# A change to a kernel

A Trainium2 kernel in Tile. Each change is traced through the code before it is run; then its result is given, and at the end why.

## The inputs

From the reference program:

~~~python
D_MODEL = 1024
BATCH = 1
SEQ = 1024
DEPTH = 1
HEAD_DIM = D_MODEL // 16
CONV_HEADS = 6
POOL_GROUPS = 4
SGU_HEADS = 6
CONV_W = CONV_HEADS * HEAD_DIM
POOL_W = POOL_GROUPS * HEAD_DIM
SGU_W = SGU_HEADS * HEAD_DIM
D_MIX = CONV_W + POOL_W + SGU_W
D_IN = 3 * CONV_W + POOL_W + 2 * SGU_W
CONV_K = 3
POOL_WINDOWS = (2, 4, 8, 16)
CHUNK = 128
N_EXPERTS = 32
N_GROUPS = 4
EXPERTS_PER_GROUP = N_EXPERTS // N_GROUPS
TOP_K = 2
D_FF = D_MODEL // 2
ROW_BLOCK = 128
ADA_CHUNKS = 6
DEEPNORM_ALPHA = (2 * DEPTH) ** 0.25
DEEPNORM_BETA = (8 * DEPTH) ** -0.25
LN_EPS = 1e-5
kernel_name = "hybrid_conv_pool_sgu_grouped_moe_deepnorm"
_drawn_inputs = setup_inputs
def setup_inputs(seed: int = 0) -> dict:
    key = jax.random.key(seed)
    ks = jax.random.split(key, 24)
    f32 = jnp.float32
    nrm = lambda k, shape, sc: jax.random.normal(k, shape, f32) * sc
    L, D = DEPTH, D_MODEL
    return {
        "x": nrm(ks[0], (BATCH, SEQ, D), 1.0),
        "c": nrm(ks[1], (BATCH, D), 1.0),
        "w_ada": nrm(ks[2], (L, D, ADA_CHUNKS * D), 0.5 * D ** -0.5),
        "b_ada": nrm(ks[3], (L, ADA_CHUNKS * D), 0.01),
        "w_in": nrm(ks[4], (L, D, D_IN), D ** -0.5),
        "conv_w": nrm(ks[5], (L, CONV_K, CONV_W), CONV_K ** -0.5),
        "conv_b": nrm(ks[6], (L, CONV_W), 0.01),
        "pool_w": nrm(ks[7], (L, POOL_GROUPS, HEAD_DIM, HEAD_DIM), HEAD_DIM ** -0.5),
        "pool_scale": 1.0 + nrm(ks[8], (L, POOL_W), 0.1),
        "sgu_ln_g": 1.0 + nrm(ks[9], (L, SGU_W), 0.01),
        "sgu_ln_b": nrm(ks[10], (L, SGU_W), 0.01),
        "sgu_w": nrm(ks[11], (L, SGU_HEADS, CHUNK, CHUNK), CHUNK ** -0.5),
        "sgu_b": 1.0 + nrm(ks[12], (L, SGU_HEADS, CHUNK), 0.01),
        "w_out": nrm(ks[13], (L, D_MIX, D), DEEPNORM_BETA * D_MIX ** -0.5),
        "ln1_g": 1.0 + nrm(ks[14], (L, D), 0.01),
        "ln1_b": nrm(ks[15], (L, D), 0.01),
        "w_router": nrm(ks[16], (D, N_EXPERTS), D ** -0.5),
        "b_router": nrm(ks[17], (N_EXPERTS,), 0.01),
        "w_gate": nrm(ks[18], (L, N_EXPERTS, D, D_FF), D ** -0.5),
        "w_up": nrm(ks[19], (L, N_EXPERTS, D, D_FF), D ** -0.5),
        "w_down": nrm(ks[20], (L, N_EXPERTS, D_FF, D), DEEPNORM_BETA * D_FF ** -0.5),
        "ln2_g": 1.0 + nrm(ks[21], (L, D), 0.01),
        "ln2_b": nrm(ks[22], (L, D), 0.01),
    }
def setup_inputs(seed=0):
    import zlib
    import numpy as np
    out = dict(_drawn_inputs(seed))
    spreads = {}
    factors = {'b_ada': 3.76,
     'conv_b': 23.793,
     'pool_scale': 6.601,
     'sgu_ln_g': 23.529,
     'sgu_ln_b': 37.513,
     'sgu_b': 25.058,
     'ln1_g': 4.267,
     'ln1_b': 4.443,
     'b_router': 5.821,
     'ln2_g': 170.983,
     'ln2_b': 172.814}
    for name, (base, spread) in spreads.items():
        noise = np.random.default_rng([zlib.crc32(name.encode()), seed]).standard_normal(out[name].shape)
        drawn = base * np.exp(spread * noise) if base else spread * noise
        out[name] = __import__('jax').numpy.asarray(drawn.astype(out[name].dtype))
    for name, factor in factors.items():
        out[name] = (out[name] * factor).astype(out[name].dtype)
    return out
~~~

## The kernel

This version passes the check below. Parts that the changes do not touch are left out, as marked.

~~~python
from contextlib import ExitStack
import concourse.bass as bass
import concourse.tile as tile
from concourse import mybir
from concourse._compat import with_exitstack
F32 = mybir.dt.float32
F32R = mybir.dt.float32r
BF = mybir.dt.bfloat16
I32 = mybir.dt.int32
U32 = mybir.dt.uint32
AF = mybir.ActivationFunctionType
OP = mybir.AluOpType
AX = mybir.AxisListType
PSUM = bass.MemoryType.PSUM
DRAM = bass.MemoryType.DRAM
P = 128
D = 1024
S = 1024
NT = S // P
KD = D // P
HD = 64
CW = 6 * HD
PW = 4 * HD
SW = 6 * HD
WINS = (2, 4, 8, 16)
NE = 32
NG = 4
EPG = NE // NG
FF = 512
KF = FF // P
ALPHA = 2.0 ** 0.25
EPS = 1e-5
NOTOK = 1 << 16
NOID = 2048
NR = 18
AHEAD, FADE = 9, 12
@with_exitstack
def hybrid_trunk(ctx: ExitStack, tc: tile.TileContext, x, c, w_ada, b_ada, w_in, conv_w, conv_b,
# ... lines 39 to 46 left out
    const = ctx.enter_context(tc.tile_pool(name="const", bufs=1))
    rp = ctx.enter_context(tc.tile_pool(name="rp", bufs=NR))
    qp = ctx.enter_context(tc.tile_pool(name="qp", bufs=12))
    sm = ctx.enter_context(tc.tile_pool(name="sm", bufs=2))
    zps = ctx.enter_context(tc.tile_pool(name="zps", bufs=3, space=PSUM))
    tps = ctx.enter_context(tc.tile_pool(name="tps", bufs=2, space=PSUM))
    dram = ctx.enter_context(tc.tile_pool(name="dram", bufs=1, space=DRAM))
    ctx.enter_context(tc.manual_schedule())
    def rt(shape, name, dt=F32):
        return rp.tile(shape, dt, tag="r", name=name)
    def qt(shape, name, dt=F32):
        return qp.tile(shape, dt, tag="q", name=name)
    def small(shape, name, dt=F32, bufs=2):
        return sm.tile(shape, dt, name=name, tag=name, bufs=bufs)
    def zp(name):
        return zps.tile([P, 2, 512], F32, tag="z", name=name)
    def tp(name):
        return tps.tile([P, 512], F32, tag="t", name=name)
    def flat(ps):
        return ps.rearrange("p a b -> p (a b)")
    def by_row(v, k):
        return v.rearrange("q (p k) -> q k p", k=k)
    def bcast(v, n):
        return bass.AP(tensor=v.tensor, offset=v.offset, ap=[[0, P], [1, n]])
# ... lines 71 to 73 left out
    def load_rows():
        for r0, v in ((0, b_ada[0:2 * D].rearrange("(b p) -> b p", p=P)), (16, conv_w.rearrange("j (b p) -> (j b) p", p=P)),
                      (25, conv_b.rearrange("(b p) -> b p", p=P)), (28, pool_scale.rearrange("(b p) -> b p", p=P)),
                      (30, sgu_ln_g[0].rearrange("(b p) -> b p", p=P)), (33, sgu_ln_b[0].rearrange("(b p) -> b p", p=P))):
            nc.scalar.dma_start(rows[r0:r0 + v.shape[0]], v)
# ... lines 79 to 81 left out
    ident = const.tile([P, P], F32, name="ident")
    nc.vector.tensor_scalar(ident, jp, 0.0, None, op0=OP.is_equal)
    upper = const.tile([P, P], BF, name="upper")
    nc.vector.tensor_scalar(upper, jp, 0.0, None, op0=OP.is_ge)
    before = const.tile([P, P], BF, name="before")
    nc.vector.tensor_scalar(before, jp, 0.0, None, op0=OP.is_gt)
    ones = const.tile([P, P], F32, name="ones")
    nc.vector.memset(ones, 1.0)
    ones_b = const.tile([P, P], BF, name="ones_b")
    nc.vector.memset(ones_b, 1.0)
    tid = const.tile([P, NT], I32, name="tid")
    nc.gpsimd.iota(tid, pattern=[[P, NT]], base=0, channel_multiplier=1)
    eid = const.tile([P, NE], F32, name="eid")
    nc.gpsimd.iota(eid, pattern=[[1, NE]], base=0, channel_multiplier=0,
                   allow_small_or_imprecise_dtypes=True)
    gkey = const.tile([P, NG], F32, name="gkey")
    nc.gpsimd.iota(gkey, pattern=[[-1, NG]], base=NG, channel_multiplier=0,
                   allow_small_or_imprecise_dtypes=True)
    rcnt = const.tile([P, 2, 16], F32, name="rcnt")
# ... lines 101 to 107 left out
    warm = const.tile([1, 1], F32, name="warm")
    eps = const.tile([P, 1], F32, name="eps")
# ... lines 110 to 112 left out
    cact = const.tile([P, KD], F32, name="cact")
    nc.scalar.activation(cact, ct_ps[:, :KD], AF.Silu)
    par = const.tile([P, 36], F32, name="par")
    def turn_rows():
        ps = tp("pt_ps")
        nc.tensor.transpose(ps[:, :36], rows, ident[:36, :36])
        nc.vector.tensor_copy(par, ps[:, :36])
        nc.vector.tensor_scalar(par[:, KD:2 * KD], par[:, KD:2 * KD], 1.0, None, op0=OP.add)
    pw = const.tile([P, 2, P], F32, name="pw")
    nc.gpsimd.memset(pw, 0.0)
    wr = const.tile([P, KD, NE], F32, name="wr")
    br = const.tile([P, NE], F32, name="br")
# ... lines 125 to 139 left out
    def turn_ws(sw_raw, g):
        ps = tp("ws_ps")
        for j in range(3):
            nc.tensor.transpose(ps[:, j * P:(j + 1) * P], sw_raw[:, 3 * g + j], ident)
        nc.vector.tensor_mul(wst[:, 3 * g:3 * g + 3], ps[:, :3 * P].rearrange("p (h t) -> p h t", t=P),
                             upper[:, None, :].to_broadcast([P, 3, P]))
    def gate_bias():
        ps = tp("gb_ps")
        for hd in range(6):
            h0 = HD * (hd % 2)
            nc.tensor.matmul(ps[h0:h0 + HD, hd // 2 * P:(hd // 2 + 1) * P], ones[:, 0:HD], wst[:, hd], start=True, stop=True)
        for j in range(3):
            nc.vector.scalar_tensor_tensor(bs[:, j], ps[:, j * P:(j + 1) * P], par[:, 33 + j:34 + j], bs[:, j],
                                           op0=OP.mult, op1=OP.add)
    table = dram.tile([(S + P) * NE, 2], I32, name="table")
    hrow = dram.tile([S, D], F32, name="hrow")
    acc_d = dram.tile([S, D], F32, name="acc_d")
    def clear_table():
        fill = qt([P, (S + P) * NE // P, 2], "fill", I32)
        nc.gpsimd.memset(fill[:, :, 0], NOTOK)
        nc.gpsimd.memset(fill[:, :, 1], 0)
        nc.gpsimd.dma_start(table.rearrange("(p j) w -> p (j w)", p=P), fill.rearrange("p j w -> p (j w)"))
    QC = D // 4
    cond = const.tile([P, 2, KD], F32, name="cond")
    xq, wq, ada_w = [], [], []
    def load_ada(g):
        for i in range(2):
            w = rt([P, 2, 4, QC], "ada_w")
            for h in range(2):
                c0 = h * D + g * QC
                nc.sync.dma_start(w[:, h], w_ada[4 * i * P:(4 * i + 4) * P, c0:c0 + QC].rearrange(
                    "(k p) c -> p k c", p=P))
            ada_w.append(w)
    def load_xq(g, half):
        if half == 0:
            xq.append(rt([P, 2, 4, QC], "x_q"))
        nc.sync.dma_start(xq[g][:, half], x[half * 512:half * 512 + 512, g * QC:(g + 1) * QC].rearrange(
            "(a p) c -> p a c", p=P))
    def load_wq(g):
        w = qt([P, 2, 3 * P], "w_q")
        nc.sync.dma_start(w, w_in[g * QC:(g + 1) * QC, V0:V0 + SW].rearrange("(k p) n -> p k n", p=P))
        wq.append(w)
    def make_cond(g):
        acc = qt([P, 2, QC], "acc0")
        for k in range(KD):
            w = ada_w[2 * g + k // 4][:, :, k % 4]
            if k == 0:
                nc.vector.tensor_scalar(acc, w, cact[:, 0:1], None, op0=OP.mult)
            else:
                nc.vector.scalar_tensor_tensor(acc, w, cact[:, k:k + 1], acc, op0=OP.mult, op1=OP.add)
            yield
# ... lines 191 to 206 left out
    def load_in(i):
        w = qt([P, KD, P], "w_in")
        c0 = order[i][2]
        nc.sync.dma_start(w, w_in[:, c0:c0 + P].rearrange("(k p) n -> p k n", p=P))
        return w
    def split_in(w):
        wh = qt([P, KD, P], "w_hi", F32R)
        nc.scalar.activation(wh, w, AF.Copy)
        wl = qt([P, KD, P], "w_lo", F32R)
        nc.vector.tensor_sub(wl, w, wh.bitcast(F32))
        return wh, wl
# ... lines 218 to 221 left out
    def load_quarter(g):
        load_ada(g)
        load_wq(g)
        load_xq(g, 0)
        load_xq(g, 1)
# ... lines 227 to 233 left out
    def make_h(half, k):
        ps = tp("xt_ps")
        for j in range(4):
            nc.tensor.transpose(ps[:, j * P:(j + 1) * P], xq[k // 2][:, half, j, k % 2 * P:(k % 2 + 1) * P], ident)
        hf = qt([P, 512], "hf")
        nc.scalar.activation(hf, ps, AF.Identity, scale=cond[:, 1, k:k + 1], bias=cond[:, 0, k:k + 1])
        o = (slice(None), k % 2, slice(half * 512, half * 512 + 512))
        nc.scalar.activation(hh[k // 2][o], hf, AF.Copy)
        nc.vector.tensor_sub(hl[k // 2][o], hf, hh[k // 2][o].bitcast(F32))
    def z_part(wh, wl, ps, k, h):
        rhh = hh[k // 2][:, k % 2, h * 512:(h + 1) * 512]
        rhl = hl[k // 2][:, k % 2, h * 512:(h + 1) * 512]
        nc.tensor.matmul(ps[:, h], wh, rhh, start=k == 0, stop=False)
        nc.tensor.matmul(ps[:, h], wh, rhl, start=False, stop=False)
        nc.tensor.matmul(ps[:, h], wl, rhh, start=False, stop=k == KD - 1)
    y = []
    def put_y(b, write):
        if not y:
            y.extend(rt([P, KD, 2 * P], f"y{i}") for i in range(4))
        for i in range(4):
            write(y[i][:, b], slice(2 * i * P, (2 * i + 2) * P))
    gc_sb, gb_sb, pool_in, mixed = {}, {}, {}, {}
    def conv(b, ps):
        pr = qt([P, S], "prod")
        nc.vector.tensor_mul(pr, ps, gc_sb[b])
        acc = qt([P, S], "conv")
        nc.scalar.activation(acc, pr, AF.Identity, scale=par[:, 22 + b:23 + b], bias=par[:, 25 + b:26 + b])
        for lag in (1, 2):
            q = 22 + b - 3 * lag
            nc.vector.scalar_tensor_tensor(acc[:, lag:], pr[:, :S - lag], par[:, q:q + 1], acc[:, lag:],
                                           op0=OP.mult, op1=OP.add)
        put_y(b, lambda o, sl: nc.vector.tensor_mul(o, acc[:, sl], gb_sb[b][:, sl]))
# ... lines 266 to 283 left out
    def pool_mix(b):
        ps = zp("pm_ps")
        for h in range(2):
            nc.tensor.matmul(ps[:, h], pw[:, b], pool_in[b][:, h * 512:(h + 1) * 512], start=True, stop=True)
        put_y(3 + b, lambda o, sl: nc.scalar.activation(o, flat(ps)[:, sl], AF.Copy, scale=par[:, 28 + b:29 + b]))
    vt, vn = {}, []
    v_mv = const.tile([P, NT, 2], F32, name="v_mv")
    def v_turn(t):
        ps = tp("v_ps")[:, :SW]
        for b in range(3):
            nc.tensor.transpose(ps[:, b * P:(b + 1) * P], vt[b][:, t * P:(t + 1) * P], ident)
        if t % 4 == 0:
            vn.append(rt([P, 4, SW], f"vn{t // 4}"))
        st = small([P, 6], "v_st")
        nc.vector.bn_stats(st, ps)
        nc.vector.bn_aggr(v_mv[:, t], st)
        nc.scalar.activation(vn[t // 4][:, t % 4], ps, AF.Copy)
    def v_norm(g):
        r = v_mv[:, 4 * g:4 * g + 4, 1]
        nc.scalar.activation(r, r, AF.Sqrt, bias=eps)
        nc.vector.reciprocal(r, r)
        for j in range(4):
            o, mv = vn[g][:, j], v_mv[:, 4 * g + j]
            nc.vector.tensor_scalar(o, o, mv[:, 0:1], mv[:, 1:2], op0=OP.subtract, op1=OP.mult)
    def sgu_mix(j):
        ps = zp("mix_ps")
        for n in range(NT):
            for h in range(2):
                hd = 2 * j + h
                nc.tensor.matmul(ps[h * HD:(h + 1) * HD, n // 4, (n % 4) * P:(n % 4 + 1) * P],
                                 vn[n // 4][:, n % 4, hd * HD:(hd + 1) * HD], wst[:, hd], start=True, stop=True)
        mixed[j] = qt([P, S], "mix")
        nc.vector.scalar_tensor_tensor(
            mixed[j].rearrange("p (n t) -> p n t", t=P), flat(ps).rearrange("p (n t) -> p n t", t=P),
            par[:, 30 + j:31 + j], bs[:, j:j + 1, :].to_broadcast([P, NT, P]), op0=OP.mult, op1=OP.add)
    g2row = const.tile([P, D], F32, name="g2row")
    later = {}
    def ada_rows(acc, i):
        ps = zp("ada_ps")
        for h in range(2):
            nc.tensor.matmul(ps[:, h], ones, acc[:, i * D + h * 512:i * D + (h + 1) * 512], start=True, stop=True)
        return flat(ps)
    def rest_of_ada():
        w = {}
        def load(i):
            if i < 2 * KD:
                j, k = 1 + i // KD, i % KD
                w[i] = rt([P, 2 * D], "ada_w")
                nc.sync.dma_start(w[i], w_ada[k * P:(k + 1) * P, j * 2 * D:(j + 1) * 2 * D])
        def begin(j):
            later[j] = rt([P, 2 * D], "ada_acc")
            nc.gpsimd.memset(later[j], 0.0)
            nc.gpsimd.dma_start(later[j][0:1], b_ada[None, j * 2 * D:(j + 1) * 2 * D])
# ... lines 337 to 348 left out
    def rows_first():
        later["g1"] = qt([P, D], "g1row")
        nc.scalar.activation(later["g1"], ada_rows(later[1], 0), AF.Copy)
        later["sh2"] = qt([P, D], "sh2")
        nc.scalar.activation(later["sh2"], ada_rows(later[1], 1), AF.Copy)
    def load_ln1():
        ln1 = later["ln1"] = rt([P, 2, D], "ln1")
        nc.gpsimd.dma_start(ln1[:, 0], bcast(ln1_g[0], D))
        nc.gpsimd.dma_start(ln1[:, 1], bcast(ln1_b[0], D))
    def rows_second():
        ln1 = later["ln1"]
        mod = later["mod"] = rt([P, 2, D], "mod")
        ps = ada_rows(later[2], 0)
        for h in range(2):
            nc.vector.scalar_tensor_tensor(mod[:, h], ps, 1.0, ln1[:, h], op0=OP.add, op1=OP.mult)
        nc.vector.tensor_add(mod[:, 1], mod[:, 1], later["sh2"])
        nc.scalar.activation(g2row, ada_rows(later[2], 1), AF.Copy)
        nc.scalar.activation(ln1, ln1, AF.Copy, scale=ALPHA)
    def finish(i, ps):
        kind, b, _ = order[i]
        if kind in ("gc", "gb", "v"):
            t = qt([P, S], kind)
            nc.scalar.activation(t, flat(ps), AF.Copy)
            {"gc": gc_sb, "gb": gb_sb, "v": vt}[kind][b] = t
        elif kind == "xc":
            conv(b, flat(ps))
        elif kind == "p":
            pool(b, flat(ps))
        else:
            put_y(5 + b, lambda o, sl: nc.vector.tensor_mul(o, flat(ps)[:, sl], mixed[b][:, sl]))
    ysp = {}
    def split_y(t, k0=0, k1=KD):
        if k0 == 0:
            ysp[t] = qt([P, KD, P], "y_hi", F32R), qt([P, KD, P], "y_lo", F32R)
        hi, lo = (v[:, k0:k1] for v in ysp[t])
        v = y[t // 2][:, k0:k1, t % 2 * P:(t % 2 + 1) * P]
        nc.scalar.activation(hi, v, AF.Copy)
        nc.vector.tensor_sub(lo, v, hi.bitcast(F32))
    woh, wol, wo_raw = [], [], []
    def load_wo(i):
        h, k = divmod(i, 4)
        w = qt([P, 2, 512], "wo_raw")
        nc.sync.dma_start(w, w_out[2 * k * P:(2 * k + 2) * P, h * 512:(h + 1) * 512].rearrange("(k p) n -> p k n", p=P))
        nc.vector.tensor_mul(w, w, later["g1"][:, None, h * 512:(h + 1) * 512].to_broadcast([P, 2, 512]))
        wo_raw.append(w)
    def split_wo(i):
        if i % 2 == 0:
            woh.append(rt([P, 4, 512], "woh", F32R))
            wol.append(rt([P, 4, 512], "wol", F32R))
        sl = slice(i % 2 * 2, i % 2 * 2 + 2)
        nc.scalar.activation(woh[-1][:, sl], wo_raw[i], AF.Copy)
        nc.vector.tensor_sub(wol[-1][:, sl], wo_raw[i], woh[-1][:, sl].bitcast(F32))
    zs3 = [zp("z_ps") for _ in range(3)]
    steps = [(h, k) for g in range(4) for h in range(2) for k in (2 * g, 2 * g + 1)]
    wq_split = {}
    def split_wq(g):
        hi, lo = qt([P, 2, 3 * P], "wq_hi", F32R), qt([P, 2, 3 * P], "wq_lo", F32R)
        nc.scalar.activation(hi, wq[g], AF.Copy)
        nc.vector.tensor_sub(lo, wq[g], hi.bitcast(F32))
        wq_split[g] = hi, lo
    def first_blocks(s):
        h, k = steps[s]
        hi, lo = wq_split[k // 2]
        for i in range(3):
            z_part(hi[:, k % 2, i * P:(i + 1) * P], lo[:, k % 2, i * P:(i + 1) * P], zs3[i], k, h)
    ada_steps = rest_of_ada()
    for _ in make_cond(0):
        pass
    load_quarter(3)
    split_wq(0)
    ahead = make_cond(1)
    for s in range(16):
        g, j = divmod(s, 4)
        make_h(*steps[s])
        for _ in range(2):
            next(ahead, None)
        if s:
            first_blocks(s - 1)
        if j == 2:
            for _ in ahead:
                pass
            if g < 3:
                split_wq(g + 1)
            if g < 2:
                ahead = make_cond(g + 2)
    raw[3] = load_in(3)
    raw[4] = load_in(4)
    first_blocks(15)
    sw_raw = load_params()
    next(ada_steps)
    split[3] = split_in(raw.pop(3))
    for i in range(3):
        finish(i, zs3[i])
    split[4] = split_in(raw.pop(4))
    raw[5] = load_in(5)
    clear_table()
    between = {(3, k): [lambda t=k: v_turn(t)] for k in range(KD)}
    between[4, 1] = [lambda: turn_ws(sw_raw, 0)]
    between[4, 4] = [lambda: turn_ws(sw_raw, 1)]
    between[5, 1] = [gate_bias]
    for b in range(2):
        between[nb - 3 + b, 3] = [lambda b=b: pool_mix(b)]
    between[nb - 2, 5] = [rows_second]
    for k in range(6):
        between.setdefault((nb - 1, k | 1), []).append(lambda k=k: split_wo(k))
    between[nb - 1, 5].append(lambda: split_y(0, 0, KD - 1))
    rows_due = None
    for i in range(3, nb):
        kind, b, _ = order[i]
        if i + 3 < nb:
            raw[i + 3] = load_in(i + 3)
        if i >= nb - 2:
            for k in range(4):
                load_wo(4 * (i - nb + 2) + k)
        if i == nb - 4:
            load_ln1()
        if kind == "u":
            sgu_mix(b)
        ps = zp("z_ps")
        for k in range(KD):
            for h in range(2):
                z_part(split[i][0][:, k], split[i][1][:, k], ps, k, h)
            for f in between.get((i, k), ()):
                f()
        del split[i]
        finish(i, ps)
        if i + 2 < nb:
            split[i + 2] = split_in(raw.pop(i + 2))
        if i in (3, 4):
            v_norm(i - 3)
        if rows_due == i:
            rows_first()
        for _ in range(2):
            if rows_due is None or i > rows_due:
                if next(ada_steps, None) == "rows":
                    rows_due = i + 1
                    break
    split_y(0, KD - 1, KD)
    for k in range(6, KD):
        split_wo(k)
    xres = {}
    def load_x(i):
        xres[i] = rt([P, 2, D], "x_res")
        nc.sync.dma_start(xres[i], x[2 * i * P:(2 * i + 2) * P].rearrange("(a p) d -> p a d", p=P))
    FIXED, BIG, DOUBLE, HALF = 4, 16, 4, P // 2
    PAIRS = (NE - BIG) // 2
    items = [(n,) for n in range(FIXED)]
    rest = [n for n in range(FIXED, BIG) if n != DOUBLE]
    rest.insert(1, DOUBLE)
    pairs = [(BIG + 2 * j, BIG + 2 * j + 1) for j in range(PAIRS)]
    for kind in "PBPBB" * 3 + "BPBBP":
        items.append((rest.pop(0),) if kind == "B" else pairs.pop(0))
    perm = const.tile([P, NE], I32, name="perm")
    place_of = {}
    def expert(n):
        if n not in place_of:
            place_of[n] = bass.ds(nc.sync.value_load(perm[0:1, n:n + 1], min_val=0, max_val=NE - 1), 1)
        return place_of[n]
    chunks, part_of = [], []
    for m in range(len(items) + 1):
        steps_ = [(w, h, m) for h in range(2) for w in (w_gate, w_up)] if m < len(items) else []
        at_ = 2 if m == 1 else len(steps_)
        steps_[at_:at_] = [(w_down, h, m - 1) for h in range(2)] if m else []
        for w, h, i in steps_:
            part = 1 + part_of[-1] if part_of else 0
            chunks += [(w, n, h) for n in items[i]]
            part_of += [part] * len(items[i])
    WHOLE = {items[0][0]} | set(range(BIG, NE))
    split_needed = [n not in WHOLE for _, n, _ in chunks]
    loaded = []
    over = {}
    def any_chunk(w, h, parts):
        t = parts[0]
        a = w.shape[1] // P // 2
        nc.gpsimd.indirect_dma_start(
            out=t, out_offset=None, in_=w.rearrange("e (p h a) n -> (e p h) (a n)", p=P, h=2, a=a),
            in_offset=bass.IndirectOffsetOnAxis(ap=over["w"][:, h:h + 1], axis=0))
        return split_tile(*parts)
    def load_chunk(queue=nc.sync):
        i = len(loaded)
        if i == len(chunks):
            return
        w, n, h = chunks[i]
        at = w[n:n + 1] if n < FIXED else w[expert(n)]
        t = rt([P, 2048], "w_raw")
        if w is w_down and n == EARLY:
            ld = queue.dma_start(t, at.rearrange("o (b p a) n -> p (o b) (a n)", b=2, p=P)[:, h])
        else:
            ld = queue.dma_start(t, at.rearrange("o (p a) n -> p (o a n)", p=P)[:, h * 2048:(h + 1) * 2048])
        if flow.last is not None:
            tc.add_manual_dep(ld.ins, flow.last.ins.name, mybir.DependencyInfo(
                mybir.DependencyClass.Sync, mybir.DependencyReason.DATA), reason="a short queue of loads")
        loaded.append(t)
        flow.used += 1
    def split_tile(w, wh=None, wl=None, later=False):
        if wh is None:
            wh = rt([P, 2048], "wh", F32R)
        nc.scalar.activation(wh, w, AF.Copy)
        if wl is None:
            wl = rt([P, 2048], "wl", F32R)
        def rest():
            nc.vector.tensor_sub(wl, w, wh.bitcast(F32))
        if later:
            return (wh, wl), rest
        rest()
        return wh, wl
    hrows, hts, bases = {}, {}, {}
    def project(t, ps, steps):
        hi, lo = ysp[t]
        for k, h in steps:
            wh, wl = (w[2 * h + k // 4][:, k % 4] for w in (woh, wol))
            nc.tensor.matmul(ps[:, h], hi[:, k], wh, start=k == 0, stop=False)
            nc.tensor.matmul(ps[:, h], hi[:, k], wl, start=False, stop=False)
            nc.tensor.matmul(ps[:, h], lo[:, k], wh, start=False, stop=k == KD - 1)
    def residual(t, ps):
        z = qt([P, D], "z1")
        st = small([P, 4], "n1_st", bufs=3)
        nm, sd = st[:, 1:2], st[:, 2:3]
        nc.vector.scalar_tensor_tensor(z, xres[t // 2][:, t % 2], ALPHA, flat(ps), op0=OP.mult, op1=OP.add,
                                       accum_out=st[:, 0:1])
        nc.vector.tensor_scalar(nm, st[:, 0:1], -1.0 / D, None, op0=OP.mult)
        h, xn = qt([P, D], "h2"), qt([P, D], "xn")
        nc.scalar.activation(h, z, AF.Square, bias=nm, accum_out=sd)
        nc.scalar.activation(sd, sd, AF.Sqrt, bias=eps, scale=1.0 / D)
        mod = later["mod"]
        nc.vector.scalar_tensor_tensor(xn, z, nm, mod[:, 0], op0=OP.add, op1=OP.mult)
        nc.vector.reciprocal(sd, sd)
        nc.vector.scalar_tensor_tensor(h, xn, sd, mod[:, 1], op0=OP.mult, op1=OP.add)
        hrows[t] = h
        nc.gpsimd.dma_start(hrow[t * P:(t + 1) * P], h)
        bases[t] = z, st
    def load_table(func):
        nc.scalar.activation(warm, eps[0:1], func)
    def store_base(t):
        (z, st), ln1 = bases.pop(t), later["ln1"]
        nc.vector.scalar_tensor_tensor(z, z, st[:, 1:2], ln1[:, 0], op0=OP.add, op1=OP.mult)
        nc.vector.scalar_tensor_tensor(z, z, st[:, 2:3], ln1[:, 1], op0=OP.mult, op1=OP.add)
        nc.gpsimd.dma_start(acc_d[t * P:(t + 1) * P], z)
    seen = const.tile([P, NE], BF, name="seen")
    nc.gpsimd.memset(seen, 0.0)
    spacer = const.tile([1, 1], F32, name="spacer")
    picks, places, logits, scatters = {}, {}, {}, []
    ids = const.tile([P, NE], I32, name="ids")
    ids_f = const.tile([P, NE], F32, name="ids_f")
    tabf = const.tile([P, NE], F32, name="tabf")
    nc.gpsimd.memset(tabf, float(NOID))
    slot = const.tile([P, P], BF, name="slot")
    nc.gpsimd.iota(slot, pattern=[[1, P]], base=0, channel_multiplier=0, allow_small_or_imprecise_dtypes=True)
    tpart = const.tile([P, NT, 2], F32, name="tpart")
# ... lines 598 to 601 left out
    GROUPS = [(0, 1, 2), (3, 4), (5, 6, 7)]
    GT = max(map(len, GROUPS))
    GROUP_OF = {t: g for g in GROUPS for t in g}
    def route_turn(t):
        h = hrows.pop(t)
        ht = qt([P, KD, P], "h2t")
        for g in range(2):
            ps = tp("h2t_ps")
            for j in range(4):
                nc.tensor.transpose(ps[:, j * P:(j + 1) * P], by_row(h, KD)[:, 4 * g + j], ident)
            nc.scalar.activation(ht[:, 4 * g:4 * g + 4], ps.rearrange("p (a b) -> p a b", b=P), AF.Copy)
        hts[t] = ht
    stack = const.tile([P, NE], F32, name="stack")
    nc.vector.tensor_reduce(stack, ident.rearrange("p (a e) -> p e a", e=NE), axis=AX.X, op=OP.add)
    lgt = {}
    def route_logits(t):
        ht = hts.pop(t)
        ps = tp("lt_ps")[:, :P]
        n = P // NE
        for k in range(KD):
            q = slice(k % n * NE, (k % n + 1) * NE)
            nc.tensor.matmul(ps[q], wr[:, k], ht[:, k], start=k < n, stop=k >= KD - n)
        lgt[t] = small([P, P], "lgt")
        nc.scalar.activation(lgt[t], ps, AF.Copy)
    def route_sum(t):
        ps = tp("lg_ps")[:, :NE]
        nc.tensor.matmul(ps, lgt.pop(t), stack, start=True, stop=True)
        g = GROUP_OF[t]
        if t == g[0]:
            logits[g] = small([P, GT, NE], "lg", bufs=1)
        nc.vector.tensor_add(logits[g][:, t - g[0]], ps, br)
# ... lines 633 to 639 left out
        def wide(v, k):
            return v.to_broadcast([P, n, k])
# ... lines 642 to 687 left out
    def route_place(g):
# ... lines 689 to 691 left out
        for j in range(n):
            earlier = [mask[:, i] for i in range(j)] + ([seen] if g[0] else [])
            nc.tensor.matmul(ps[:, j], before, mask[:, j], start=True, stop=not earlier)
            for i, e in enumerate(earlier):
# ... lines 696 to 706 left out
    def route_list(g):
        n = len(g)
        at, who = places[g][2:]
        ps = tp("tab_ps")[:, :NE]
        for i in range(4 * n):
            nc.tensor.matmul(ps, at[:, i // 2], who[:, i // 4, i // 2 % 2, i % 2], start=i == 0, stop=i == 4 * n - 1)
        if g[-1] < NT - 1:
            nc.vector.tensor_add(tabf, tabf, ps)
        else:
            nc.vector.tensor_add(ids_f, tabf, ps)
            nc.vector.tensor_copy(ids, ids_f)
    def route_store(g):
        n = len(g)
        di, pay = places.pop(g)[:2]
        for j in range(n):
            for q in range(2):
                nc.gpsimd.memset(spacer, 0.0)
                st = nc.gpsimd.indirect_dma_start(
                    out=table, out_offset=bass.IndirectOffsetOnAxis(ap=di[:, j, q:q + 1], axis=0),
                    in_=pay[:, j, q], in_offset=None)
                for o in scatters:
                    tc.declare_no_dep(st.ins, o.ins, reason="slots of other assignments")
                scatters.append(st)
# ... lines 730 to 732 left out
    def slots_used():
        return flow.used + flow.others
    def take(later=False):
        i = flow.taken
        flow.taken += 1
        if not split_needed[i]:
            return (loaded[i],)
        flow.used += 1
        return split_tile(loaded[i], later=later)
    def fill(reserve, queue=nc.sync):
        while (len(loaded) < len(chunks) and slots_used() + reserve < NR and
               (not flow.gone or len(loaded) - flow.gone < max(AHEAD, NR - len(loaded) // FADE))):
            load_chunk(queue)
    def parts_gone(last, n):
        flow.last = last
        for i in range(flow.gone, flow.gone + n):
            ready.pop(0)
            flow.used -= 1 + split_needed[i]
        flow.gone += n
        now = part_of[flow.gone] if flow.gone < len(chunks) else 0
        while (flow.taken < len(loaded) and part_of[flow.taken] - now < flow.lead and
               (not split_needed[flow.taken] or slots_used() + 1 < NR)):
            ready.append(take())
        fill(2)
    def keep_warm(n):
        ps = zp("warm_ps")
        for _ in range(n):
            nc.tensor.matmul(ps[:, 0], ident, g2row[:, 0:512], start=True, stop=True)
    EARLY = items[0][0]
    SIDES = (slice(0, HALF), slice(HALF, P))
    bound = S - 1
    early = {}
    def gather(idx, dst, rows=S):
        nc.gpsimd.indirect_dma_start(
            out=dst[0:idx.shape[0]], out_offset=None, in_=hrow[0:rows],
            in_offset=bass.IndirectOffsetOnAxis(ap=idx, axis=0), bounds_check=rows - 1, oob_is_err=False)
    def early_gather():
        at = early["ids"] = const.tile([HALF, 1], I32, name="early_ids")
        nc.vector.tensor_copy(at, tabf[0:HALF, EARLY:EARLY + 1])
        x_ = early["x"] = qt([P, D], "x_e")
        nc.scalar.activation(x_[0:HALF], g2row[0:HALF], AF.Copy, scale=0.0)
        gather(at, x_, GROUPS[-1][0] * P)
    def early_pad():
        ps = tp("pad_ps")
        nc.tensor.matmul(ps[:, 0:1], ones_b, seen[:, EARLY:EARLY + 1], start=True, stop=True)
        pad = small([1, 1], "e_pad", bufs=1)
        nc.vector.tensor_scalar(pad, ps[0:1, 0:1], float(HALF), 0.0, op0=OP.subtract, op1=OP.min)
        nc.vector.tensor_sub(seen[0:1, EARLY:EARLY + 1], seen[0:1, EARLY:EARLY + 1], pad)
    def early_turn():
        x_ = early.pop("x")
        xt = early["xt"] = qt([P, KD, HALF], "x_te")
        ps = tp("xe_ps")
        for j in range(KD):
            nc.tensor.transpose(ps[:, j * HALF:(j + 1) * HALF], by_row(x_, KD)[0:HALF, j], ident[0:HALF, 0:HALF])
        nc.scalar.activation(xt.rearrange("p a b -> p (a b)"), ps, AF.Copy)
    def gate_up_half(xt, ps, k, m, w):
        for k in range(k, k + 4):
            for i, sl in enumerate(SIDES):
                c0 = (k % 4) * 512 + i * 2 * P
                last = nc.tensor.matmul(ps[sl, m, 0:2 * P], xt[:, k], w[:, c0:c0 + 2 * P],
                                        start=k == 0, stop=k == KD - 1)
        return last
    def swiglu_half(ps):
        gh = qt([P, 2, 2 * P], "m_ghe")
        nc.scalar.activation(gh[:, 0], ps[:, 0, 0:2 * P], AF.Silu)
        nc.vector.tensor_mul(gh[:, 1], gh[:, 0], ps[:, 1, 0:2 * P])
        return gh[:, 1]
    def turn_half(h):
        ps = tp("mhe_ps")
        for j in range(2):
            nc.tensor.transpose(ps[:, j * P:(j + 1) * P], by_row(h, 2)[:, j], ident)
        ht = qt([P, 2, P], "m_hte")
        nc.scalar.activation(ht.rearrange("p a b -> p (a b)"), ps[:, 0:2 * P], AF.Copy)
        return ht
    def down_half(ht, ps, i, w):
        for a in range(2):
            for j, sl in enumerate(SIDES):
                last = nc.tensor.matmul(ps[sl, 0], ht[:, a, SIDES[i]], w[:, a * D + j * 512:a * D + j * 512 + 512],
                                        start=a + i == 0, stop=a + i == 2)
        return last
    def half_lists(v):
        ps = tp("hl_ps")
        for j in range(2):
            for sl in SIDES:
                nc.tensor.matmul(ps[sl, j:j + 1], ident[:, SIDES[j]], v, start=True, stop=True)
        return ps[:, 0:2]
    AHEAD_SPLIT = 2
    GU_ORDER = ((0, 0), (0, 1), (4, 0), (4, 1))
# ... lines 821 to 891 left out
    left = const.tile([P, 2, NE], F32, name="left")
    trips = const.tile([P, NE], F32, name="trips")
    trip_i = const.tile([P, 1], I32, name="trip_i")
    rowbase = const.tile([P, 3], F32, name="rowbase")
# ... lines 896 to 901 left out
    tie_c = const.tile([P, 1], F32, name="tie_c")
    eid_c = const.tile([P, 1], F32, name="eid_c")
    nc.gpsimd.iota(tie, pattern=[[-1, NE]], base=NE - 1, channel_multiplier=0, allow_small_or_imprecise_dtypes=True)
    nc.gpsimd.memset(tie[:, 0:FIXED], 0.0)
    nc.gpsimd.iota(tie_c, pattern=[[0, 1]], base=NE - 1, channel_multiplier=-1, allow_small_or_imprecise_dtypes=True)
    nc.gpsimd.iota(eid_c, pattern=[[0, 1]], base=0, channel_multiplier=1, allow_small_or_imprecise_dtypes=True)
    place_ids = const.tile([P, NE], I32, name="place_ids")
    wts = const.tile([P, NE], F32, name="wts")
    pair_ids = const.tile([P, PAIRS], I32, name="pair_ids")
    pair_wts = const.tile([P, PAIRS], F32, name="pair_wts")
    upper_ids = const.tile([P, PAIRS], I32, name="upper_ids")
# ... lines 913 to 915 left out
    def rank_experts():
# ... lines 917 to 922 left out
        nc.vector.scalar_tensor_tensor(key, cnt, float(NE), tie, op0=OP.mult, op1=OP.add)
        for n in range(FIXED):
            nc.vector.memset(key[:, n:n + 1], float((4 * S + FIXED - n) * NE))
        key_c = small([NE, 1], "k_keyc", bufs=1)
        nc.vector.scalar_tensor_tensor(key_c, ps[0:NE, NE:NE + 1], float(NE), tie_c[0:NE], op0=OP.mult, op1=OP.add)
        nc.vector.scalar_tensor_tensor(key_c, eid_c[0:NE], float(FIXED), key_c, op0=OP.is_ge, op1=OP.mult)
        own = small([NE, 1], "k_own", bufs=1)
        nc.vector.tensor_scalar(own, eid_c[0:NE], float(FIXED), None, op0=OP.is_lt)
        top = small([NE, 1], "k_top", bufs=1)
        nc.vector.tensor_scalar(top, eid_c[0:NE], float(-NE), float((4 * S + FIXED) * NE), op0=OP.mult, op1=OP.add)
        nc.vector.scalar_tensor_tensor(key_c, own, top, key_c, op0=OP.mult, op1=OP.add)
        scr = work[0:NE, 1, NE:2 * NE]
# ... lines 935 to 941 left out
    def place_experts(cnt, diag):
# ... lines 943 to 945 left out
        at = small([P, 1], "o_at")
        nc.vector.tensor_scalar(at, ps[:, DOUBLE:DOUBLE + 1], float(P * NE), None, op0=OP.add)
        cap = left[:, 1]
        nc.vector.tensor_scalar(cap, ps[:, NE:2 * NE], float(BIG), float(-HALF), op0=OP.is_ge, op1=OP.mult)
        two = work[:, 1, 2 * NE:3 * NE]
        nc.vector.tensor_scalar(two, ps[:, NE:2 * NE], float(DOUBLE), float(P), op0=OP.is_equal, op1=OP.mult)
        nc.vector.scalar_tensor_tensor(cap, cap, float(P), two, op0=OP.add, op1=OP.add)
        nc.vector.tensor_sub(left[:, 0], cnt, cap)
        over["at"] = at
    def entries(at):
        ti = small([P, 1], "o_ti", I32)
        nc.vector.tensor_add(ti, at, rowbase[:, 2:3])
        tb = small([P, 2], "o_tb", I32)
        nc.gpsimd.indirect_dma_start(out=tb, out_offset=None, in_=table,
                                     in_offset=bass.IndirectOffsetOnAxis(ap=ti, axis=0))
        over["t"] = tb
    def turn_lists(v):
        ps = tp("lt_ps")
        nc.tensor.transpose(ps[0:NE, 0:P], v, ident)
        t = work[0:NE, 2]
        nc.vector.tensor_copy(t, ps[0:NE, 0:P])
        return t
    def sort_lists(t, by_place, by_pair):
        ps = tp("ls_ps")
        nc.tensor.matmul(ps[:, 0:NE], t, onto, start=True, stop=True)
        nc.vector.tensor_copy(place_f, ps[:, 0:NE])
        nc.vector.tensor_copy(by_place, place_f)
        two = place_f[:, BIG:].rearrange("p (j i) -> p i j", i=2)
        nc.vector.tensor_copy(by_pair[0:HALF], two[0:HALF, 0])
        second = work[:, 4, 0:PAIRS]
        nc.vector.tensor_copy(second, two[:, 1])
        return second
    def shift_pairs(second, *by_pair):
        ps = tp("sh_ps")
        nc.tensor.matmul(ps[HALF:P, 0:PAIRS], ident[:, 0:HALF], second, start=True, stop=True)
        for v in by_pair:
            nc.vector.tensor_copy(v[HALF:P], ps[HALF:P, 0:PAIRS])
    def most_left():
        v8 = small([P, 8], "o_v8")
# ... lines 985 to 999 left out
    def count_trips():
        nc.vector.tensor_scalar(trips, left[:, 0], 0.0, None, op0=OP.is_gt)
        for m in range(1, S // P):
            nc.vector.scalar_tensor_tensor(trips, left[:, 0], float(m * P), trips, op0=OP.is_gt, op1=OP.add)
        tot = small([P, 1], "o_tot")
        nc.vector.tensor_reduce(tot, trips, axis=AX.X, op=OP.add)
        nc.vector.tensor_copy(trip_i, tot)
    def weight_rows(ef):
        at = small([P, 1], "o_at")
        nc.vector.tensor_scalar(at, ef[:, 0:1], float(2 * P), None, op0=OP.mult)
        wi = small([P, 2], "o_wi", I32)
        nc.vector.tensor_scalar(wi, rowbase[:, 0:2], at, None, op0=OP.add)
        over["w"] = wi
    seq = [(m, i) for m, it in enumerate(items) for i in range(2 if it == (DOUBLE,) else 1)]
    def pair_of(b):
        it = items[b[0]]
        return (it[0] - BIG) // 2 if len(it) > 1 else None
    def is_whole(b):
        return b != "x" and items[b[0]][0] in WHOLE
    def slots(b):
        j = pair_of(b)
        if j is not None:
            return pair_ids[:, j:j + 1]
        if b[1]:
            return over["t"][:, 0:1]
        n = items[b[0]][0]
        return (ids if n < FIXED else place_ids)[:, n:n + 1]
    def weights(b):
        j = pair_of(b)
        if j is not None:
            return pair_wts[:, j:j + 1]
        if b[1]:
            return over["t"].bitcast(F32)[:, 1:2]
        n = items[b[0]][0]
        return tab.bitcast(F32)[:, n, 1:2] if n < FIXED else wts[:, n:n + 1]
    xs, hs = {}, {}
    def turn_part(e, src, g):
        whole = is_whole(e)
        if g == 0:
            xs[e] = ((qt([P, KD, P], "x_t"),) if whole else
                     (qt([P, KD, P], "x_hi", F32R), qt([P, KD, P], "x_lo", F32R)))
        hi = xs[e][0]
# ... lines 1042 to 1050 left out
    def gate_up_part(e, ps, k, m, part):
        hi, lo = xs[e]
        wh, wl = part
        for k in range(k, k + 4):
            o = slice((k % 4) * 512, (k % 4 + 1) * 512)
            nc.tensor.matmul(ps[:, m], hi[:, k], wh[:, o], start=k == 0, stop=False)
            nc.tensor.matmul(ps[:, m], hi[:, k], wl[:, o], start=False, stop=False)
            last = nc.tensor.matmul(ps[:, m], lo[:, k], wh[:, o], start=False, stop=k == KD - 1)
        return last
    def columns(parts):
        return zip((slice(0, P),) if len(parts) == 1 else (slice(0, HALF), slice(HALF, P)), parts)
    def gate_up_whole(e, ps, k, m, parts):
        xt, = xs[e]
        for k in range(k, k + 4):
            o = slice((k % 4) * 512, (k % 4 + 1) * 512)
            for sl, (w,) in columns(parts):
                last = nc.tensor.matmul(ps[sl, m], xt[:, k, sl], w[:, o], start=k == 0, stop=k == KD - 1)
        return last
    def down_whole(ht, ps, i, parts):
        for k in (2 * i, 2 * i + 1):
            for h in range(2):
                o = slice((k % 2) * D + h * 512, (k % 2) * D + h * 512 + 512)
                for sl, (w,) in columns(parts):
                    last = nc.tensor.matmul(ps[sl, h], ht[:, k, sl], w[:, o], start=k == 0, stop=k == KF - 1)
        return last
    def swiglu(e, ps):
        gh = qt([P, 2, FF], "m_gh")
        g, h = gh[:, 0], gh[:, 1]
        nc.scalar.activation(g, ps[:, 0], AF.Silu)
        nc.vector.tensor_mul(h, g, ps[:, 1])
        hs[e] = h
    def turn_h(e):
        h = hs.pop(e)
        ps = tp("mh_ps")
        for j in range(KF):
            nc.tensor.transpose(ps[:, j * P:(j + 1) * P], by_row(h, KF)[:, j], ident)
        if is_whole(e):
            ht = qt([P, KF, P], "m_ht")
            nc.scalar.activation(ht.rearrange("p a b -> p (a b)"), ps, AF.Copy)
            return ht
        hl_ = qt([P, 2, KF, P], "m_hl", F32R)
        hi, lo = hl_[:, 0], hl_[:, 1]
        nc.scalar.activation(hi.rearrange("p a b -> p (a b)"), ps, AF.Copy)
        nc.vector.tensor_sub(lo.rearrange("p a b -> p (a b)"), ps, hi.rearrange("p a b -> p (a b)").bitcast(F32))
        return hi, lo
    def down_part(hl_, ps, i, part):
        hi, lo = hl_
        wh, wl = part
        for k in (2 * i, 2 * i + 1):
            for h in range(2):
                o = slice((k % 2) * D + h * 512, (k % 2) * D + h * 512 + 512)
                nc.tensor.matmul(ps[:, h], hi[:, k], wh[:, o], start=k == 0, stop=False)
                nc.tensor.matmul(ps[:, h], hi[:, k], wl[:, o], start=False, stop=False)
                last = nc.tensor.matmul(ps[:, h], lo[:, k], wh[:, o], start=False, stop=k == KF - 1)
        return last
    def scattered(b):
        j = pair_of(b)
        return [slots(b)] if j is None else [pair_ids[0:HALF, j:j + 1], upper_ids[:, j:j + 1]]
    def give(ps, wgt, places):
        o = qt([P, D], "m_o")
        nc.vector.scalar_tensor_tensor(o, flat(ps), wgt, g2row, op0=OP.mult, op1=OP.mult)
        for idx in places:
            nc.gpsimd.indirect_dma_start(
                out=acc_d, out_offset=bass.IndirectOffsetOnAxis(ap=idx, axis=0), in_=o[0:idx.shape[0]], in_offset=None,
                bounds_check=bound, oob_is_err=False, compute_op=OP.add)
    def scale_half(ps):
        o = qt([P, D // 2], "m_oe")
        for i, sl in enumerate(SIDES):
            nc.vector.tensor_mul(o[sl], ps[sl, 0], g2row[sl, i * 512:(i + 1) * 512])
        return o
    def give_half(ps, j):
        nc.vector.tensor_copy(half_wts, half_lists(tab.bitcast(F32)[:, EARLY, 1:2]))
        for i, o in enumerate((early.pop("o"), scale_half(ps))):
            nc.vector.tensor_scalar(o, o, half_wts[:, i:i + 1], None, op0=OP.mult)
            nc.gpsimd.indirect_dma_start(
                out=acc_d.rearrange("s (h n) -> (s h) n", h=2),
                out_offset=bass.IndirectOffsetOnAxis(ap=half_ids[:, i:i + 1], axis=0), in_=o, in_offset=None,
                bounds_check=2 * S - 1, oob_is_err=False, compute_op=OP.add)
    sent = [0]
    ln2 = []
    def load_ln2():
        ln2.append(rt([P, 2, D], "ln2"))
        nc.sync.dma_start(ln2[0][:, 0], bcast(ln2_g[0], D))
        nc.sync.dma_start(ln2[0][:, 1], bcast(ln2_b[0], D))
    def gather_to(q):
        while sent[0] < min(q, len(seq)):
            gather(slots(seq[sent[0]]), xg[sent[0] % 3])
            sent[0] += 1
    def turn_blocks(m, g):
        for b in seq:
            if b[0] == m:
                turn_part(b, xg[seq.index(b) % 3], g)
    gather(upper_ids[:, 0:1], xg[2])
    gather_to(3)
    ranks, lists = [], []
    half_ids = const.tile([P, 2], I32, name="half_ids")
    half_wts = const.tile([P, 2], F32, name="half_wts")
    upper_c = const.tile([P, 1], F32, name="upper_c")
    nc.vector.tensor_scalar(upper_c, eid_c, float(HALF), None, op0=OP.is_ge)
    ht = turn_half(early.pop("h"))
    ranks.extend(rank_experts())
    po = zp("d_ps")
    for i in range(2):
        down_half(ht, po, i, loaded[6 + i])
    first[0][1]()
    place_experts(*ranks)
    first[1][1]()
    for g in range(2):
        turn_blocks(0, g)
    early["o"] = scale_half(po)
    ready += pre + [w for w, _ in first]
    fill(0)
    route_store(GROUPS[-1])
    tab = const.tile([P, NE, 2], I32, name="tab")
    nc.gpsimd.dma_start(tab, table[0:P * NE].rearrange("(p e) w -> p e w", p=P))
    def tab_weights():
        w = work[:, 5, 0:NE]
        nc.vector.tensor_copy(w, tab.bitcast(F32)[:, :, 1])
        lists.append(turn_lists(w))
    steps_between = {
        (0, 0): lambda: entries(over.pop("at")),
        (0, 1): lambda: lists.append(turn_lists(ids_f)),
        (0, 2): lambda: nc.vector.tensor_scalar(half_ids, half_lists(ids_f[:, EARLY:EARLY + 1]), 2.0, upper_c,
                                                op0=OP.mult, op1=OP.add),
        (0, 3): lambda: lists.append(sort_lists(lists.pop(), place_ids, pair_ids)),
        (1, 0): lambda: shift_pairs(lists.pop(), pair_ids, upper_ids),
        (1, 1): tab_weights,
        (1, 2): lambda: lists.append(sort_lists(lists.pop(), wts, pair_wts)),
        (1, 3): lambda: shift_pairs(lists.pop(), pair_wts),
    }
    done = []
    for m in range(len(items)):
        nxt = m + 1 < len(items)
        now = [b for b in seq if b[0] == m]
        ps = [zp("gu_ps") for _ in now]
        def gate_up(i):
            parts = ready[:len(items[m])]
            for b, p in zip(now, ps):
                last = (gate_up_half(xs[b][0][:, :, SIDES[1]], p, *GU_ORDER[i], parts[0][0]) if m == 0 else
                        gate_up_whole(b, p, *GU_ORDER[i], parts) if is_whole(b) else
                        gate_up_part(b, p, *GU_ORDER[i], parts[0]))
            if i == 3:
                for b, p in zip(now, ps):
                    if m == 0:
                        hs[b] = swiglu_half(p)
                    else:
                        swiglu(b, p)
            parts_gone(last, len(parts))
        def down(blocks, turned, between=None):
            it = items[blocks[0][0]]
            whole = is_whole(blocks[0])
            po = [zp("d_ps") for _ in blocks]
            for i in range(2):
                parts = ready[:len(it)]
                for p, v in zip(po, turned):
                    last = (down_half(v, p, i, parts[0][0]) if it == items[0] else
                            down_whole(v, p, i, parts) if whole else down_part(v, p, i, parts[0]))
                if i == 0 and between:
                    between()
                parts_gone(last, len(parts))
            for b, p in zip(blocks, po):
                if it == items[0]:
                    give_half(p, 1)
                else:
                    give(p, weights(b), scattered(b))
        def small_step(i):
            if (m, i) in steps_between:
                steps_between[m, i]()
        gate_up(0)
        small_step(0)
        gather_to(sum(b[0] <= m for b in seq) + 3)
        flow.lead = 3 if nxt else 4
        if m:
            turned = [turn_half(hs.pop(b)) if m == 1 else turn_h(b) for b in done]
        gate_up(1)
        small_step(1)
        if m == 1:
            down(done, turned)
        if nxt:
            turn_blocks(m + 1, 0)
        flow.lead = 3
        gate_up(2)
        small_step(2)
        if nxt:
            turn_blocks(m + 1, 1)
        gate_up(3)
        small_step(3)
        if m == 1:
            count_trips()
        if m > 1:
            final = []
            down(done, turned, None if nxt else lambda: final.extend(turn_h(b) for b in now))
        if not nxt:
            load_ln2()
            down(now, final)
        done = now
    trip = nc.values_load(trip_i[0:1, 0:1], min_val=0, max_val=S * 2 // P - 1)
    sets = [[rt([P, 2048], n, d) for n, d in (("w_raw", F32), ("wh", F32R), ("wl", F32R))] for _ in range(4)]
    sets = iter(sets + sets[:2])
    with tc.For_i(0, trip, 1):
        ef = most_left()
        weight_rows(ef)
        t = over["t"]
        gather(t[:, 0:1], xg[0])
        for g in range(2):
            turn_part("x", xg[0], g)
        ps = zp("gu_ps")
        for k, m in GU_ORDER:
            gate_up_part("x", ps, k, m, any_chunk((w_gate, w_up)[m], k // 4, next(sets)))
        swiglu("x", ps)
        hl_ = turn_h("x")
        po = zp("d_ps")
        for i in range(2):
            down_part(hl_, po, i, any_chunk(w_down, i, next(sets)))
        give(po, t.bitcast(F32)[:, 1:2], [t[:, 0:1]])
    ln2 = ln2[0]
    zt = []
    for t in range(NT):
        if t % 2 == 0:
            zt.append(rt([P, 2, D], "z2"))
        nc.sync.dma_start(zt[-1][:, t % 2], acc_d[t * P:(t + 1) * P])
    mv2 = const.tile([P, NT, 2], F32, name="mv2")
    def first_stats(t):
        z, mv = zt[t // 2][:, t % 2], mv2[:, t]
        st = small([P, 2, 6], "n2_st")
        for h in range(2):
            nc.vector.bn_stats(st[:, h], z[:, h * 512:(h + 1) * 512])
        nc.vector.bn_aggr(mv, st)
        nc.vector.tensor_scalar(mv[:, 0:1], mv[:, 0:1], -1.0, None, op0=OP.mult)
        nc.scalar.activation(mv[:, 1:2], mv[:, 1:2], AF.Sqrt, bias=eps)
    def mean(t):
        scr = qt([P, D], "scr")
        nc.scalar.activation(scr, zt[t // 2][:, t % 2], AF.Copy, scale=-1.0 / D, accum_out=mv2[:, t, 0:1])
    def deviation(t):
        mv = mv2[:, t]
        scr = qt([P, D], "scr")
        nc.scalar.activation(scr, zt[t // 2][:, t % 2], AF.Square, bias=mv[:, 0:1], accum_out=mv[:, 1:2])
        nc.scalar.activation(mv[:, 1:2], mv[:, 1:2], AF.Sqrt, bias=eps, scale=1.0 / D)
    def affine(t):
        z, mv = zt[t // 2][:, t % 2], mv2[:, t]
        nc.vector.reciprocal(mv[:, 1:2], mv[:, 1:2])
        nc.vector.scalar_tensor_tensor(z, z, mv[:, 0:1], ln2[:, 0], op0=OP.add, op1=OP.mult)
        w = D // 2 if t == NT - 1 else D
        for o in range(0, D, w):
            sl = slice(o, o + w)
            nc.vector.scalar_tensor_tensor(z[:, sl], z[:, sl], mv[:, 1:2], ln2[:, 1, sl], op0=OP.mult, op1=OP.add)
            nc.sync.dma_start(out[t * P:(t + 1) * P, sl], z[:, sl])
    first_stats(0)
    mean(1)
    for t in range(NT):
        if t + 1 < NT:
            deviation(t + 1)
        if t + 2 < NT:
            mean(t + 2)
        affine(t)
_INS = ["x", "c", "w_ada", "b_ada", "w_in", "conv_w", "conv_b", "pool_w", "pool_scale", "sgu_ln_g", "sgu_ln_b",
        "sgu_w", "sgu_b", "w_out", "ln1_g", "ln1_b", "w_router", "b_router", "w_gate", "w_up", "w_down",
        "ln2_g", "ln2_b"]
def kernel(**inputs):
    import numpy as _np
    import concourse.bacc as _bacc
    from concourse.bass_utils import run_bass_kernel_spmd as _run
    nc = _bacc.Bacc("TRN2", target_bir_lowering=False, num_devices=1)
    arrays, args = {}, {}
    for name in _INS:
        a = _np.ascontiguousarray(inputs[name])
        arrays[f"in_{name}_dram"] = a
        args[name] = nc.dram_tensor(f"in_{name}_dram", a.shape, mybir.dt.from_np(a.dtype), kind="ExternalInput").ap()
    out = nc.dram_tensor("out_0_dram", (1, S, D), F32, kind="ExternalOutput").ap()
# ... lines 1320 to 1324 left out
~~~

## The check

Each version is built for the chip and then run in the instruction-level simulator with its race detector on. The run must end, and the outputs must be finite and agree with the reference within bounds. A version can fail by a data race, a semaphore race, a deadlock, NaN or inf, wrong values, a read of memory that it has not written, or a refusal by the build. The simulator fills memory that was never written with NaN and refuses most reads of bytes that still belong to an earlier tile. Tile gives a tile its slot at its first write; tiles of one tag take their slots in the order in which the code first writes them, while other ready work may be reordered; a deadlock over slots is found when the kernel is built.

## Change 1, to the kernel above

~~~diff
--- before.py
+++ after.py
@@ -490,13 +490,13 @@
     def load_x(i):
         xres[i] = rt([P, 2, D], "x_res")
         nc.sync.dma_start(xres[i], x[2 * i * P:(2 * i + 2) * P].rearrange("(a p) d -> p a d", p=P))
-    FIXED, BIG, DOUBLE, HALF = 4, 16, 4, P // 2
+    FIXED, BIG, DOUBLE, HALF = 3, 16, 3, P // 2
     PAIRS = (NE - BIG) // 2
     items = [(n,) for n in range(FIXED)]
     rest = [n for n in range(FIXED, BIG) if n != DOUBLE]
     rest.insert(1, DOUBLE)
     pairs = [(BIG + 2 * j, BIG + 2 * j + 1) for j in range(PAIRS)]
-    for kind in "PBPBB" * 3 + "BPBBP":
+    for kind in "PBBPBPBBPBPBBPBBPBBBP":
         items.append((rest.pop(0),) if kind == "B" else pairs.pop(0))
     perm = const.tile([P, NE], I32, name="perm")
     place_of = {}
@@ -1218,7 +1218,7 @@
                 steps_between[m, i]()
         gate_up(0)
         small_step(0)
-        gather_to(sum(b[0] <= m for b in seq) + 3)
+        gather_to(sum(b[0] <= m for b in seq) + (3 if m else 2))
         flow.lead = 3 if nxt else 4
         if m:
             turned = [turn_half(hs.pop(b)) if m == 1 else turn_h(b) for b in done]
~~~

### Trace

1. The hunks.
- Hunk 1a: `FIXED` 4 to 3, `DOUBLE` 4 to 3. Touches `items`, `rest`, `seq`, `chunks`, `slots`, `weights`, `tie`, `key`, `cap`, `expert`.
- Hunk 1b: a new order string of "P" and "B". Touches `items`, and the use of the "r" slots.
- Hunk 2: at m=0 `gather_to` gets `+2` instead of `+3`. Touches `xg[0..2]`, `sent`, `over["t"]`, `place_ids`, `pair_ids`.

2. Does the string match the lists? `rest` = 4..15, then `insert(1, 3)`: [4, 3, 5, ..., 15], 13 entries. `pairs` has 8. The string is P B B P B P B B P B P B B P B B P B B B P: 21 letters. P stands at positions 0, 3, 5, 8, 10, 13, 16, 20, which gives 8; B is 13. Both lists empty exactly. `items` has 24 entries, as before.

3. The new `items`: 0:(0,), 1:(1,), 2:(2,), 3:(16,17), 4:(4,), 5:(3,) the double. `seq` indices: 0:(0,0), 1:(1,0), 2:(2,0), 3:(3,0) pair 0, 4:(4,0), 5:(5,0), 6:(5,1). Before, index 3 was fixed expert 3 and pair 0 stood at index 4.

4. The gathers against the writers of their indices. `gather_to(3)` before the loop sends 0, 1, 2, all reading `ids[:, n]` with n < 3.
- m=0: target 1+2 = 3, nothing is sent. With +3 the pair would read `pair_ids` before step (0,3). Hunk 2 avoids this.
- m=1: after `small_step(0)`, target 2+3 = 5, so indices 3 and 4 are sent in one call. Index 3 reads `pair_ids[:, 0:1]`: the lower half comes from `sort_lists` at (0,3), the upper half from `shift_pairs` at (1,0), which runs one line earlier. Index 4 reads `place_ids[:, 4:5]`, written at (0,3). Both are written.
- m=2: target 6, index 5 reads `place_ids[:, 3]`. m=3: target 7, index 6 reads `over["t"]`, written by `entries` at (0,0).

5. Is an `xg` buffer overwritten before it is turned? After `gate_up(0)` of trip m, items up to m are turned, since `turn_blocks(m + 1, ...)` ran in trip m-1... for item m. At m=1, index 3 goes to `xg[0]` (last held index 0, turned before the loop) and index 4 to `xg[1]` (index 1, turned in trip 0). `xg[2]` holds index 2, turned later in trip 1. At m=4, target 8, index 7 goes to `xg[1]`, whose index 4 was turned in trip 3; indices 5 and 6 in `xg[2]` and `xg[0]` are intact. At m=5 the sum is 7, target 10: indices 8 and 9 go to `xg[2]` and `xg[0]`, both turned in trip 4. On the last trips `min(q, len(seq))` caps at 25. No unturned buffer is hit, and Tile orders the write-after-read on these tiles.

6. Weights of the blocks. Pair 0 is item 3, and its `down` runs in trip 4. `pair_wts` is complete at (1,3), `wts` at (1,2), `upper_ids` at (1,0). Expert 0 still uses `give_half` in trip 1. Items 1 and 2 read `tab`. Each read follows its writer in program order.

7. Ranking. `key` for n < 3 is `(4*S + 3 - n) * NE`, and `top` is `-NE*e + (4*S + 3) * NE`, the same value. `tie[:, 0:FIXED]` follows `FIXED`. Place 3 is now the largest non-fixed expert and receives `cap` = 2P through `DOUBLE`; `at` reads `ps[:, DOUBLE]`. Overflow beyond `cap` goes through `count_trips` and the `For_i` loop, so a changed ranking does not drop tokens by these lines. The rest of `rank_experts` and `place_experts` is left out.

8. `perm` reads. `load_chunk` calls `expert(n)`, a `value_load` of `perm`, for n >= `FIXED`. Chunk order: item 0 takes 0-3; item 1 with the down of item 0 takes 4-9 (`loaded[6 + i]` is unchanged); item 2 with the down of item 1 takes 10-15. The first chunk that needs `perm` is now 16 (expert place 16); before it was 22. Can chunk 16 be loaded before `perm` is written? `fill` loads while `slots_used() + reserve < NR` = 18. Chunks 4, 5, 8, 9 and 10 on need a split, and a taken split counts twice. `place_experts` is called before the printed `fill(0)`; the line that writes `perm`, the earlier `fill` calls and `flow.others` are left out. The printed `fill(0)` and the `fill(2)` in `parts_gone` come after `rank_experts` and `place_experts`. An earlier unseen fill would need 17 live chunks out of 18 slots to reach chunk 16, while other "r" tiles such as `mod` and `ln1` share the tag.

9. Slots. A pair part uses two raw slots, and a split part uses two by `flow` count. `fill` and `parts_gone` keep the count at or below `NR` whatever the order. Could `ready` run short? A pair's chunks share one `part_of`, so both are taken within the lead. The new neighbourhoods (B before P, P-B-double, closing P) all have the same two-slot parts, and the double needs two "z" tiles for gate-up plus one for `po` in trip 5, three of three, then one plus two in trip 6, with the earlier `ps` released by `swiglu`.

10. Weighing. No printed line shows a fault. The riskiest access is the read of `pair_ids[:, 0:1]` at m=1, closed by `small_step(0)` running `shift_pairs` directly before `gather_to`. Second is the earlier `perm` read at chunk 16, bounded by `slots_used() + reserve < NR`. A slot deadlock from the new order remains a small possibility. The forecast is a pass.

Verdict before the run: it passes the check (chance of passing: 80 in 100).

### Result

The version passed the check.

## Why change 1 passed

A near version read memory that it had not written, or went out of bounds:

~~~text
RuntimeError: Attempt to read data for sbuf tensor pair_ids_2936 (id: 352) accessed memory that's uninitialized
~~~

From that version to this one:

~~~diff
--- before.py
+++ after.py
@@ -1219,5 +1219,5 @@
         gate_up(0)
         small_step(0)
-        gather_to(sum(b[0] <= m for b in seq) + 3)
+        gather_to(sum(b[0] <= m for b in seq) + (3 if m else 2))
         flow.lead = 3 if nxt else 4
         if m:
~~~

With `FIXED` = 3, `items` begins (0,), (1,), (2,), (16,17), (4,), (3,), so `seq[3]` is pair 0, and `slots` gives its gather `pair_ids[:, 0:1]`. In the earlier kernel `seq[3]` was fixed expert 3, which read `ids`.

The rule comes from the code: a gather must be traced after every step that writes the index values it needs. `pair_ids[0:HALF]` is written by `sort_lists` at step (0, 3), and `pair_ids[HALF:P]` by `shift_pairs` at step (1, 0).

The near version kept `+ 3`. At m=0 its target is 1+3 = 4, so `seq[3]` is gathered right after `small_step(0)`, before either writer. That matches the message, which reports an uninitialized read of `pair_ids_2936`. The message names no instruction, but this gather is the only printed read of `pair_ids` that the differing line moves.

With `(3 if m else 2)` the target at m=0 is 3 and `sent[0]` is already 3, so nothing is sent. At m=1 the target is 5: `seq[3]` and `seq[4]` go out directly after `small_step(0)` has traced `shift_pairs`. Their buffers `xg[0]` and `xg[1]` were turned before the loop and in trip 0.

What the near version would gather on a chip from unwritten indices is not run.

The trace in hindsight. The forecast was right. Step 4 decided it: it found that `+3` at m=0 would read `pair_ids` before its writers, and that `shift_pairs` at (1, 0) precedes the delayed gather. Two side claims were false, and neither touched the result. Step 8 said that chunks from 10 on need a split, but the chunks of a pair, such as 16 to 23, belong to `WHOLE` and need none. Step 9 called a B before a P and the closing P new, but the old string `"PBPBB" * 3 + "BPBBP"` already has both. Step 7 rested partly on left-out lines of `rank_experts` and `place_experts`. Step 8 rested on the unseen write of `perm` and the unseen `fill` calls, and its slot bound was an estimate. Step 9 argued the slot count from `flow` without its starting values. The pass settles, for this build and these inputs in the simulator, the `perm` read at chunk 16 and the slot deadlock left open in step 10.

To carry over. When a change reorders items that a loop prefetches ahead, list for the first trips which index tile each prefetched gather reads, and check that every step writing the index values it needs is traced before the gather.
